# A change to a kernel

A Trainium2 kernel in raw Bass for eight cores. Each change is traced through the code before it is run; then its result is given, and at the end why.

## The inputs

From the reference program:

~~~python
D_MODEL = 1024
BATCH = 1
SEQ = 256
DEPTH = 1
PLE_DIM = 256
MOBA_HEADS = 8
MOBA_HEAD_DIM = 64
MOBA_BLOCK = 256
MOBA_TOPK = 3
MOBA_Q_CHUNK = 32
ROPE_THETA = 500000.0
PARTIAL_ROT = MOBA_HEAD_DIM // 4
MOBA_W = MOBA_HEADS * MOBA_HEAD_DIM
MLA_HEADS = 8
MLA_Q_LORA = 512
MLA_KV_LORA = 256
MLA_NOPE = 64
MLA_ROPE = 32
MLA_V = 64
MLA_QK = MLA_NOPE + MLA_ROPE
MLA_ROPE_THETA = 10000.0
ATTN_Q_BLOCK = 128
PEER_HEADS = 8
PEER_N_KEYS = 128
PEER_N_EXPERTS = PEER_N_KEYS * PEER_N_KEYS
PEER_KEY_DIM = 256
PEER_TOPK = 16
PEER_TOKEN_CHUNK = 128
N_BRANCH = 2
IN_SPLITS = [MOBA_W, 2 * MOBA_W, 3 * MOBA_W, 3 * MOBA_W + MLA_Q_LORA,
             3 * MOBA_W + MLA_Q_LORA + MLA_KV_LORA,
             3 * MOBA_W + MLA_Q_LORA + MLA_KV_LORA + MLA_ROPE,
             3 * MOBA_W + MLA_Q_LORA + MLA_KV_LORA + MLA_ROPE + D_MODEL]
IN_COLS = 3 * MOBA_W + MLA_Q_LORA + MLA_KV_LORA + MLA_ROPE + N_BRANCH * D_MODEL
DEEPNORM_ALPHA = (2.0 * DEPTH) ** 0.25
NEG_INF = -1e30
def setup_inputs(seed: int = 0) -> dict:
    key = jax.random.key(seed)
    ks = jax.random.split(key, 24)
    f32 = jnp.float32
    L, D = DEPTH, D_MODEL
    def nrm(k, shape, scale):
        return jax.random.normal(k, shape, f32) * scale
    return {
        "x": nrm(ks[0], (BATCH, SEQ, D), 1.0),
        "p": nrm(ks[1], (DEPTH, BATCH, SEQ, PLE_DIM), 1.0),
        "w_in": nrm(ks[2], (L, D, IN_COLS), D ** -0.5),
        "b_gates": nrm(ks[3], (L, N_BRANCH, D), 0.02),
        "mla_q_norm": 1.0 + nrm(ks[4], (L, MLA_Q_LORA), 0.02),
        "w_q_up": nrm(ks[5], (L, MLA_Q_LORA, MLA_HEADS * MLA_QK), MLA_Q_LORA ** -0.5),
        "mla_kv_norm": 1.0 + nrm(ks[6], (L, MLA_KV_LORA), 0.02),
        "w_kv_up": nrm(ks[7], (L, MLA_KV_LORA, MLA_HEADS * (MLA_NOPE + MLA_V)), MLA_KV_LORA ** -0.5),
        "w_branch_moba": nrm(ks[8], (L, MOBA_W, D), MOBA_W ** -0.5),
        "w_branch_mla": nrm(ks[9], (L, MLA_HEADS * MLA_V, D), (MLA_HEADS * MLA_V) ** -0.5),
        "w_out": nrm(ks[10], (L, D, D), D ** -0.5 * DEEPNORM_BETA),
        "ln1_g": 1.0 + nrm(ks[11], (L, D), 0.02),
        "ln1_b": nrm(ks[12], (L, D), 0.02),
        "peer_w_q": nrm(ks[13], (L, D, PEER_HEADS * PEER_KEY_DIM), D ** -0.5),
        "peer_sub_keys": nrm(ks[14], (L, PEER_HEADS, 2, PEER_N_KEYS, PEER_KEY_DIM // 2), (PEER_KEY_DIM // 2) ** -0.5),
        "peer_u": nrm(ks[15], (L, PEER_N_EXPERTS, D), D ** -0.5),
        "peer_v": nrm(ks[16], (L, PEER_N_EXPERTS, D), DEEPNORM_BETA),
        "w_ple_proj": nrm(ks[17], (L, PLE_DIM, D), PLE_DIM ** -0.5 * DEEPNORM_BETA),
        "w_ple_gate": nrm(ks[18], (L, D, D), D ** -0.5),
        "b_ple_gate": nrm(ks[19], (L, D), 0.02),
        "ln2_g": 1.0 + nrm(ks[20], (L, D), 0.02),
        "ln2_b": nrm(ks[21], (L, D), 0.02),
    }
def setup_inputs(seed=0):
    import zlib
    import numpy as np
    out = dict(_drawn_inputs(seed))
    spreads = {}
    factors = {'b_gates': 8.0,
     'mla_q_norm': 7.383,
     'mla_kv_norm': 5.68,
     'b_ple_gate': 30.446,
     'ln2_g': 8.792,
     'ln2_b': 8.126}
    for name, (base, spread) in spreads.items():
        noise = np.random.default_rng([zlib.crc32(name.encode()), seed]).standard_normal(out[name].shape)
        drawn = base * np.exp(spread * noise) if base else spread * noise
        out[name] = __import__('jax').numpy.asarray(drawn.astype(out[name].dtype))
    for name, factor in factors.items():
        out[name] = (out[name] * factor).astype(out[name].dtype)
    return out
~~~

## The kernel

This version passes the check below. Parts that the changes do not touch are left out, as marked.

~~~python
from contextlib import ExitStack
import numpy as np
import concourse.bass as bass
from concourse import mybir
CORES = 8
P = 128
D = 1024
T = 256
NT = T // P
KD = D // P
TC = T // CORES
Q = P // TC
DQ = D // Q
KQ = DQ // P
H = 8
DH = 64
ROT = DH // 4
QLORA, KVLORA, ROPE = 512, 256, 32
DQK = DH + ROPE
W = H * DH
Q0, K0, V0, CQ0, CKV0 = 0, W, 2 * W, 3 * W, 3 * W + QLORA
GATE0 = CKV0 + KVLORA + ROPE
CKR = KVLORA + ROPE
KL, KK, KW = QLORA // P, KVLORA // P, W // P
PH, NK, DKH, TK = 8, 128, 128, 16
HP = 2 * PH
HQ = HP // Q
PLE = 256
KP = PLE // P
EXPERTS = NK * NK
GATHERS = PH * TK // Q
SLOTS = 8
LATE = 2
EXPERTS_FROM = (0, TK // 2, TK)
PLE_EARLY = 3
WE = 4
HALVES = 2
HC = DQ // HALVES
PROJ_BANKS = (2, 6)
ROUTE_BANKS = ((4, 5, 6), (0, 1, 3))
ALPHA = 2.0 ** 0.25
LN_EPS, RMS_EPS = 1e-5, 1e-6
NEG = -1e30
LOWEST = -3.0e38
# ... lines 45 to 47 left out
ALU = mybir.AluOpType
ACT = mybir.ActivationFunctionType
AX_X = mybir.AxisListType.X
M_ID, M_TOK, M_IOTA, M_COLS = 0, P, P + TC, P + TC + TK
HEAD = KD * (T + CKR)
C_POS, C_ROPE = 0, 1
ROPE_W = ROT + ROPE
OWN = NT
C_QN = C_ROPE + (NT + 1) * ROPE_W
C_KVN = C_QN + KL
C_P = C_KVN + KK
C_COLS = C_P + KP * TC
R_GATE, R_LN1, R_PLE, R_LN2 = 0, 2, 4, 5
ROWS = 7
R_POS, R_SEL = ROWS * DQ, ROWS * DQ + T
ROW_CHUNKS = R_SEL // 512
KB = 1024
class Steps:
    def __init__(self, sem):
        self.sem = sem
        self.n = 0
    def done(self, ins):
        ins.then_inc(self.sem, 1)
        self.n += 1
    def wait(self, eng):
        eng.wait_ge(self.sem, self.n)
def memory(nc):
    m = {}
    base = -(-nc.sbuf_base // 32) * 32
    def put(name, shape, off, dt=F32):
        m[name] = nc.alloc_sbuf_tensor_at(name, shape, dt, offset=base + off)
        return off + -(-int(np.prod(shape[1:])) * 4 // 32) * 32
    a, b, c, d = 0, 32 * KB, 64 * KB, 84 * KB
    o = put("w_k", [P, KD, W], a)
    o = put("w_v", [P, KD, W], o)
    assert o <= b
    put("w_br", [P, 2 * KW, D], a)
    put("pwq1", [P, KD, D], a)
    o = put("w_q", [P, KD, W], b)
    o = put("w_cq", [P, KD, QLORA], o)
    assert o <= c
    put("w_gate1", [P, KD, D], b)
    put("pwq0", [P, KD, D], b)
    o = put("w_q_up", [P, KL, H * DQK], c)
    o = put("w_kv_up", [P, KK, 2 * W], o)
    assert o <= d
    o = put("subk", [P, HP, NK], c)
    put("w_ple_proj", [P, HALVES * KP, Q * HC], o)
    put("w_gate0", [P, KD, D], d)
    put("w_out1", [P, KD // 2, D], d)
    put("w_ple_gate", [P, KD, D], d)
    for s in range(SLOTS):
        half = SLOTS // 2
        put(f"uv{s}", [P, 2 * D], (b if s < half else a) + s % half * 2 * D * 4)
    o = put("made", [P, M_COLS], d + 32 * KB)
    o = put("steps", [P, P], o, I32)
    o = put("turns", [P, TC], o, I32)
    o = put("count", [P, TK], o, I32)
    o = put("rows", [P, ROWS, DQ], o)
    o = put("mask", [P, T], o)
    o = put("x_own", [P, DQ], o)
# ... lines 109 to 121 left out
    t = put("yT", [P, 2, P], t)
    t = put("sig", [P, 2, DQ], t)
    assert t <= keys + NT * W * 4
    r = put("pq", [P, HQ, DKH], keys)
# ... lines 126 to 172 left out
    o = put("hT", [P, KQ, P], o)
    o = put("w_out0", [P, KD // 2, D], o)
    assert base + o <= nc.sbuf_usable_end, (base + o, nc.sbuf_usable_end)
    head = m["head"][:, 0:HEAD].rearrange("p (k d) -> p k d", k=KD)
    m["xT"], m["w_ckv"], m["consts"] = head[:, :, 0:T], head[:, :, T:T + CKR], m["head"][:, HEAD:HEAD + C_COLS]
    return m
WIDE = ("w_k", "w_q", "w_v", "w_cq", "w_gate0", "w_gate1", "w_br", "w_out", "pwq0", "pwq1")
BLOCKS = ("w_ple_gate", "w_ple_proj")
GAP = 1024
HEAD_PARTS = (0, HEAD // 2, HEAD + C_COLS)
PIECES = {"head": 2, "rows4": 1, "w_k": 2, "w_q": 1, "w_v": 2, "w_cq": 1, "w_kv_up": 1, "w_q_up": 1,
          "w_gate0": 1, "w_gate1": 1, "w_br": 2, "w_out0": 2, "w_out1": 2, "subk": 1, "pwq0": 4, "pwq1": 4, "w_ple_gate": KD,
          "w_ple_proj": HALVES * KP}
SIGNALS = (
    "rows_full rows_ready x_own_full x_own_ready ckv_full k_full q_full cq_full cq_mean_full v_full ckvT_full krT_full kT_full qT_full cqT_full qup_full knT_full "
    "vm_full gate_full qmT_full scores_full probsT_full y_full yT_full branch_full mergedT_full mix_full mean_full "
    "var_full hT_full hrep_full pq_full pqT_full sims_full proj_full rT_full logits_full mean2_full var2_full "
    "ckv_squared cq_squared k_copied q_copied cq_copied krT_ready kT_ready qz_ready v_ready knT_ready vm_ready "
    "qm_split sig_ready probs_ready probsT_ready yT_ready mergedT_ready hT_ready hrep_ready pq_ready pqT_ready "
    "ckv_root cq_root std_ready std2_ready centred bias2_ready gate_exp gelu_ready ple_sig rT_even rT_odd "
    "zeroed steps_made consts_made ckv_ready k_roped q_roped ckvT_ready cqT_ready qm_roped nmax_ready gate_biased y_ready merged_ready "
    "mean_part var_part h_ready experts_ready gate_in dot_ready diag_ready r_ready mean2_part var2_part out_ready "
    "late_experts_ready out_written values_done dve_step").split()
def rope(nc, dve, dv, src, dst, tmp, table, heads, rot, done):
    half = rot // 2
    cos = table[:, 0:half].unsqueeze(1).to_broadcast([P, heads, half])
    sin = table[:, half:rot].unsqueeze(1).to_broadcast([P, heads, half])
    a, b = (tmp[:, i, 0:heads * rot].rearrange("p (h d) -> p h d", d=rot) for i in range(2))
    for part in (slice(0, half), slice(half, rot)):
        dv.done(nc.vector.tensor_tensor(a[:, :, part], src[:, :, part], cos, ALU.mult))
    dv.done(nc.vector.scalar_tensor_tensor(out=b[:, :, 0:half], in0=src[:, :, half:rot], scalar=-1.0, in1=sin, op0=ALU.mult,
                                           op1=ALU.mult))
    dv.done(nc.vector.tensor_tensor(b[:, :, half:rot], src[:, :, 0:half], sin, ALU.mult))
    dv.wait(dve)
    done.done(nc.vector.tensor_tensor(dst, a, b, ALU.add))
    done.wait(dve)
def program(nc, io):
# ... lines 210 to 213 left out
    pT = m["consts"][:, C_P:C_P + KP * TC].rearrange("p (k t) -> p k t", k=KP)
    rows, small = m["rows"], m["small"]
    ss, rs = small[:, 0:NT], small[:, NT:2 * NT]
    cq_ss, cq_rs = small[:, 4:5], small[:, 5:6]
    mx, nmx, den, rden = (small[:, 8 + 4 * i:12 + 4 * i] for i in range(4))
    sums, squares, root = (small[:, 32 + 2 * i:34 + 2 * i] for i in range(3))
    sums2, squares2, mean_neg, var_bias = small[:, 74:76], small[:, 76:78], small[:, 78:79], small[:, 79:80]
    nbest, total, inverse = small[:, 64:66], small[:, 66:68], small[:, 68:70]
    warm, rms_eps, ln_eps = small[:, 70:72], small[:, 72:73], small[:, 73:74]
    with ExitStack() as ctx:
        ps = [ctx.enter_context(nc.psum_tensor(f"bank{b}", [P, 512], F32)) for b in range(8)]
        s = {n: ctx.enter_context(nc.semaphore(n)) for n in SIGNALS}
        loaded = {n: [ctx.enter_context(nc.semaphore(f"{n}_piece{i}_in")) for i in range(count)] for n, count in PIECES.items()}
        v_in = [ctx.enter_context(nc.semaphore(f"late_v{i}_in")) for i in range(LATE)]
        uv_in = [ctx.enter_context(nc.semaphore(f"uv_slot{i}_in")) for i in range(SLOTS)]
        block = ctx.enter_context(nc.Block())
        def tile(bank, c, a, b):
            return ps[bank][c * TC:(c + 1) * TC, a:b]
        def cut(x, c):
            return x[:, c * TC:(c + 1) * TC]
        def arrived(eng, name, k=0):
            steps = m[name].shape[1] // PIECES[name]
            if k % steps == 0:
                eng.wait_ge(loaded[name][k // steps], 16)
        @block.sync
        def _(sp):
            def load(name, pieces=None):
                steps = m[name].shape[1] // PIECES[name]
                for i in range(PIECES[name]) if pieces is None else pieces:
                    k = slice(i * steps, (i + 1) * steps)
                    sp.dma_start(m[name][:, k], io[name][:, k]).then_inc(loaded[name][i], 16)
            for i in range(PIECES["head"]):
                part = slice(HEAD_PARTS[i], HEAD_PARTS[i + 1])
                sp.dma_start(m["head"][:, part], io["head"][:, part]).then_inc(loaded["head"][i], 16)
            for name in ("rows4", "w_k", "w_q", "w_cq", "w_v", "w_kv_up", "w_q_up", "w_gate0"):
                load(name)
            sp.wait_ge(s["cq_full"], 1)
            load("w_gate1")
            sp.wait_ge(s["v_full"], 1)
            load("w_br")
            load("w_out0")
            sp.wait_ge(s["qup_full"], 1)
            sp.wait_ge(s["vm_full"], NT)
            load("subk")
            sp.wait_ge(s["gate_full"], 1)
            load("w_out1")
            sp.wait_ge(s["gate_full"], 2)
            load("pwq0")
            sp.wait_ge(s["branch_full"], 2)
            load("pwq1")
            sp.wait_ge(s["mix_full"], 1)
            load("w_ple_gate", range(PLE_EARLY))
            sp.wait_ge(s["out_ready"], 1)
            sp.dma_start(io["out"], m["y_out"][:]).then_inc(s["out_written"], 16)
            sp.wait_ge(s["out_written"], 16)
        @block.gpsimd
        def _(pool):
            def gather(dst, table, index, arrived):
                pool.indirect_dma_start(out=dst, out_offset=None, in_=table, in_offset=bass.IndirectOffsetOnAxis(ap=index, axis=0)
                                        ).then_inc(arrived, 16)
            nc.gpsimd.iota(m["steps"][:], pattern=[[-1, P]], base=0, channel_multiplier=1)
            nc.gpsimd.iota(m["count"][:], pattern=[[1, TK]], base=0, channel_multiplier=0).then_inc(s["steps_made"], 1)
            for g in range(GATHERS - LATE):
                if g in EXPERTS_FROM:
                    pool.wait_ge(s["experts_ready"], EXPERTS_FROM.index(g) + 1)
                if g >= SLOTS:
                    pool.wait_ge(s["values_done"], g - SLOTS + 1)
                else:
                    pool.wait_ge(s["pq_full"], g // (SLOTS // 2) + 1)
                gather(m[f"uv{g % SLOTS}"][:], io["uv"], m["expert"][:, g:g + 1], uv_in[g % SLOTS])
            halves = io["uv"].rearrange("e (w d) -> (e w) d", w=2)
            pool.wait_ge(s["late_experts_ready"], 1)
            for w in range(2):
                for i in range(LATE):
                    g = GATHERS - LATE + i
                    pool.wait_ge(s["values_done"], g - SLOTS + 1)
                    gather(m[f"uv{g % SLOTS}"][:, w * D:(w + 1) * D], halves, m["half_row"][:, w, i:i + 1],
                           (uv_in[g % SLOTS], v_in[i])[w])
            for k in range(PLE_EARLY, KD):
                pool.dma_start(m["w_ple_gate"][:, k], io["w_ple_gate"][:, k]).then_inc(loaded["w_ple_gate"][k], 16)
            for k in range(HALVES * KP):
                pool.dma_start(m["w_ple_proj"][:, k], io["w_ple_proj"][:, k]).then_inc(loaded["w_ple_proj"][k], 16)
        @block.tensor
        def _(pe):
            def all_tokens(name, bank, full):
                cols = m[name].shape[2]
                for k in range(KD):
                    arrived(pe, name, k)
                    for n in range(NT):
                        last = nc.tensor.matmul(ps[bank + n][:, 0:cols], m["xT"][:, k, n * P:(n + 1) * P],
                                                m[name][:, k, :], start=(k == 0), stop=(k == KD - 1))
                last.then_inc(full, 1)
            def quartered(bank, at, cols, stationary, name, first=True, begin=0, steps=None, final=True):
                steps = m[name].shape[1] if steps is None else steps
                for k in range(steps):
                    arrived(pe, name, begin + k)
                    for c in range(Q):
                        last = nc.tensor.matmul(tile(bank, c, at, at + cols), stationary(k),
                                                m[name][:, begin + k, c * cols:(c + 1) * cols],
                                                start=(first and k == 0), stop=(final and k == steps - 1))
                return last
            def turn(bank, at, x, width=P):
                return nc.tensor.transpose(ps[bank][0:width, at:at + P], x, ident)
            own = lambda k: m["xT"][:, k, 0:TC]
            of = lambda x: lambda k: cut(m[x][:, k % KQ, :], k // KQ)
            for k in range(KD):
                if k % (KD // PIECES["head"]) == 0:
                    pe.wait_ge(loaded["head"][k // (KD // PIECES["head"])], 16)
                for n in range(NT):
                    last = nc.tensor.matmul(ps[n][:, 0:CKR], m["xT"][:, k, n * P:(n + 1) * P], m["w_ckv"][:, k, :],
                                            start=(k == 0), stop=(k == KD - 1))
            last.then_inc(s["ckv_full"], 1)
            arrived(pe, "rows4")
            for i in range(ROW_CHUNKS):
                nc.tensor.matmul(ps[4 + i][:, :], m["rows4"][:, R_SEL:R_SEL + P], m["rows4"][:, i * 512:(i + 1) * 512],
                                 start=True, stop=True).then_inc(s["rows_full"], 1)
            all_tokens("w_k", 2, s["k_full"])
            pe.wait_ge(s["consts_made"], 1)
            for k in range(KD):
                c, i = divmod(k, KQ)
                last = nc.tensor.matmul(tile(7, c, i * P, (i + 1) * P), own(k), ident, start=True, stop=True)
            last.then_inc(s["x_own_full"], 1)
            pe.wait_ge(s["ckv_ready"], NT)
            for k in range(KK):
                for n in range(NT):
                    last = turn(0, (k * NT + n) * P, m["ckv"][:, n, k * P:(k + 1) * P])
            last.then_inc(s["ckvT_full"], 1)
            for n in range(NT):
                last = turn(1, n * P, m["ckv"][:, n, KVLORA:CKR], ROPE)
            last.then_inc(s["krT_full"], 1)
            quartered(6, 0, P, own, "w_q").then_inc(s["q_full"], 1)
            pe.wait_ge(s["x_own_ready"], 1)
            quartered(7, 0, P, own, "w_cq").then_inc(s["cq_full"], 1)
            for n in range(NT):
                pe.wait_ge(s["k_roped"], n + 1)
                for c in range(KW):
                    last = turn(2 + n, c * P, m["k"][:, n, c * P:(c + 1) * P])
                last.then_inc(s["kT_full"], 1)
            pe.wait_ge(s["cq_copied"], 1)
            turn(7, P, m["cq"][:]).then_inc(s["cqT_full"], 1)
            pe.wait_ge(s["q_roped"], 1)
            turn(6, P, m["q"][:]).then_inc(s["qT_full"], 1)
            all_tokens("w_v", 4, s["v_full"])
            pe.wait_ge(s["kT_ready"], NT)
            pe.wait_ge(s["cq_squared"], 1)
            nc.tensor.matmul(ps[3][:, 0:1], m["avg"][:], cq_ss, start=True, stop=True).then_inc(s["cq_mean_full"], 1)
            arrived(pe, "w_kv_up")
            pe.wait_ge(s["ckvT_ready"], 1)
            pe.wait_ge(s["krT_ready"], 1)
            for c in range(KW):
                for k in range(KK):
                    last = nc.tensor.matmul(ps[c // 2][:, c % 2 * T:(c % 2 + 1) * T],
                                            m["w_kv_up"][:, k, c * P:(c + 1) * P], m["ckvT"][:, k, :],
                                            start=(k == 0), stop=(k == KK - 1))
                if c % 2:
                    last.then_inc(s["knT_full"], 1)
            pe.wait_ge(s["cq_root"], 1)
            for n in range(NT):
                for k in range(KK):
                    last = nc.tensor.matmul(ps[2 + n][:, 0:W], m["ckvT"][:, k, n * P:(n + 1) * P],
                                            m["w_kv_up"][:, k, W:2 * W], start=(k == 0), stop=(k == KK - 1))
                last.then_inc(s["vm_full"], 1)
            pe.wait_ge(s["cqT_ready"], 1)
            quartered(7, 2 * P, 2 * DQK, lambda k: cut(m["cqT"], k), "w_q_up").then_inc(s["qup_full"], 1)
            pe.wait_ge(s["qz_ready"], 1)
            pe.wait_ge(s["v_ready"], NT)
            for e in range(2):
                for c in range(Q):
                    last = nc.tensor.matmul(tile(4, c, e * T, (e + 1) * T), cut(m["qz"][:, e, :], c), m["kT"][:, c, :],
                                            start=True, stop=True)
            last.then_inc(s["scores_full"], 1)
            pe.wait_ge(s["vm_ready"], NT)
            quartered(2, 0, DQ, own, "w_gate0").then_inc(s["gate_full"], 1)
            pe.wait_ge(s["qm_roped"], 2)
            turn(7, 0, m["qm"][:, 0:P])
            for e in range(2):
                last = turn(7, (1 + e) * P, m["qm"][:, P + e * ROPE:P + (e + 1) * ROPE], ROPE)
            last.then_inc(s["qmT_full"], 1)
            pe.wait_ge(s["qm_split"], 1)
            pe.wait_ge(s["knT_ready"], 2)
            for e in range(2):
                for c in range(Q):
                    nc.tensor.matmul(tile(5, c, e * T, (e + 1) * T), cut(m["qnz"][:, e, :], c), m["knT"][:, c, :],
                                     start=True, stop=False)
                    last = nc.tensor.matmul(tile(5, c, e * T, (e + 1) * T), cut(m["qrT"][:, e, :], c), m["krT"][:],
                                            start=False, stop=True)
            last.then_inc(s["scores_full"], 1)
            for b in range(2):
                pe.wait_ge(s["probs_ready"], 2 * b + 2)
                for e in range(2):
                    for n in range(NT):
                        last = turn(6 + b, (e * NT + n) * P, m["probs"][:, 2 * b + e, n * P:(n + 1) * P])
                last.then_inc(s["probsT_full"], 1)
            quartered(3, 0, DQ, own, "w_gate1").then_inc(s["gate_full"], 1)
            for b, values in enumerate(("v", "vm")):
                pe.wait_ge(s["probsT_ready"], b + 1)
                for e in range(2):
                    for n in range(NT):
                        for c in range(Q):
                            h = 2 * c + e
                            last = nc.tensor.matmul(tile(b, c, e * DH, (e + 1) * DH), cut(m["probsT"][:, 2 * b + e, n, :], c),
                                                    m[values][:, n, h * DH:(h + 1) * DH], start=(n == 0), stop=(n == NT - 1))
                last.then_inc(s["y_full"], 1)
            for b in range(2):
                pe.wait_ge(s["y_ready"], 2 * b + 2)
                turn(b, P, m["y"][:, b, :]).then_inc(s["yT_full"], 1)
            for b in range(2):
                pe.wait_ge(s["yT_ready"], b + 1)
                quartered(4 + b, 0, DQ, lambda k: cut(m["yT"][:, b, :], k), "w_br", begin=b * KW, steps=KW).then_inc(s["branch_full"], 1)
            pe.wait_ge(s["merged_ready"], 1)
            for i in range(KQ):
                last = turn(6, i * P, m["z"][:, i * P:(i + 1) * P])
            last.then_inc(s["mergedT_full"], 1)
            pe.wait_ge(s["mergedT_ready"], 1)
            quartered(7, 0, DQ, of("mergedT"), "w_out0", final=False)
            quartered(7, 0, DQ, lambda k: of("mergedT")(KD // 2 + k), "w_out1", first=False).then_inc(s["mix_full"], 1)
            pe.wait_ge(s["mean_part"], 1)
            nc.tensor.matmul(ps[0][:, 0:1], m["avg"][:], sums[:, 0:1], start=True, stop=True).then_inc(s["mean_full"], 1)
            pe.wait_ge(s["var_part"], 1)
            nc.tensor.matmul(ps[0][:, 2:3], m["avg"][:], squares[:, 0:1], start=True, stop=True).then_inc(s["var_full"], 1)
            pe.wait_ge(s["h_ready"], 1)
            for i in range(KQ):
                last = turn(1, i * P, m["h"][:, i * P:(i + 1) * P])
            last.then_inc(s["hT_full"], 1)
            def repeat(c):
                nc.tensor.matmul(ps[(2, 7)[c // 2]][:, c % 2 * DQ:(c % 2 + 1) * DQ], m["select"][:, c].rearrange("p j t -> p (j t)"),
                                 m["h"][:], start=True, stop=True).then_inc(s["hrep_full"], 1)
            repeat(0)
            pe.wait_ge(s["hT_ready"], 1)
            for e, (pq, turned, sims) in enumerate(ROUTE_BANKS):
                quartered(pq, 0, 2 * DKH, of("hT"), f"pwq{e}").then_inc(s["pq_full"], 1)
                pe.wait_ge(s["pq_ready"], e + 1)
                for i in range(2):
# ... lines 447 to 460 left out
            for c in range(Q):
                nc.tensor.matmul(tile(4, c, 0, DQ), cut(ident, c), rows[:, R_PLE, :], start=True, stop=False)
            for g in range(GATHERS):
                pe.wait_ge(s["diag_ready"], g + 1)
# ... lines 465 to 475 left out
            pe.wait_ge(s["rT_odd"], 1)
            quartered(4, 0, DQ, of("rT"), "w_ple_gate", first=False).then_inc(s["logits_full"], 1)
            for i in range(HALVES):
                for k in range(KP):
# ... lines 480 to 485 left out
            for i in range(HALVES):
                first, final = i == 0, i == HALVES - 1
                pe.wait_ge(s["mean2_part"], i + 1)
                mean = nc.tensor.matmul(ps[0][:, 0:1], m["avg"][:], sums2[:, i:i + 1], start=first, stop=final)
                if final:
                    mean.then_inc(s["mean2_full"], 1)
                pe.wait_ge(s["var2_part"], i + 1)
                square = nc.tensor.matmul(ps[3][:, 0:1], m["avg"][:], squares2[:, i:i + 1], start=first, stop=final)
            square.then_inc(s["var2_full"], 1)
        @block.scalar
        def _(act):
            def copy(dst, src):
                return nc.scalar.activation(dst, src, ACT.Copy)
            def spread(i, z, centred, var_part, var_full, std_ready):
                nc.scalar.activation(warm[:, 0:1], ident[:, 0:1], ACT.Sqrt)
                act.wait_ge(centred, 1)
                nc.scalar.activation(m["squared"][:], z, ACT.Square, accum_out=squares[:, i:i + 1]).then_inc(var_part, 1)
                act.wait_ge(var_full, 1)
                nc.scalar.activation(root[:, i:i + 1], ps[0][:, 2:3], ACT.Sqrt, bias=ln_eps).then_inc(std_ready, 1)
            act.wait_ge(s["ckv_full"], 1)
            for n in range(NT):
                nc.scalar.activation(m["sig"][:, n, :], ps[n][:, 0:KVLORA], ACT.Square,
                                     accum_out=ss[:, n:n + 1]).then_inc(s["ckv_squared"], 1)
            act.wait_ge(s["zeroed"], 1)
            act.wait_ge(s["ckv_squared"], NT)
            nc.scalar.activation(rs, ss, ACT.Sqrt, bias=rms_eps, scale=1.0 / KVLORA).then_inc(s["ckv_root"], 1)
            for i in range(ROW_CHUNKS):
                act.wait_ge(s["rows_full"], i + 1)
                chunk = rows[:].rearrange("p r d -> p (r d)")[:, i * 512:min((i + 1) * 512, ROWS * DQ)]
                copy(chunk, ps[4 + i][:, 0:chunk.shape[1]]).then_inc(s["rows_ready"], 1)
            act.wait_ge(s["k_full"], 1)
# ... lines 517 to 532 left out
            for e in range(2):
                r = slice(e * DH, (e + 1) * DH)
                last = copy(m["qz"][r, e, :], ps[6][r, P:2 * P])
            last.then_inc(s["qz_ready"], 1)
            act.wait_ge(s["v_full"], 1)
            for n in range(NT):
# ... lines 539 to 544 left out
            for n in range(NT):
                act.wait_ge(s["vm_full"], n + 1)
                copy(m["vm"][:, n, :], ps[2 + n][:, 0:W]).then_inc(s["vm_ready"], 1)
            act.wait_ge(s["qmT_full"], 1)
            for e in range(2):
# ... lines 550 to 562 left out
            for b in range(2):
                act.wait_ge(s["gate_biased"], b + 1)
                nc.scalar.activation(m["sig"][:, b, :], m["sig"][:, b, :], ACT.Sigmoid).then_inc(s["sig_ready"], 1)
            act.wait_ge(s["mergedT_full"], 1)
            copy(m["mergedT"][:].rearrange("p i t -> p (i t)"), ps[6][:, 0:DQ]).then_inc(s["mergedT_ready"], 1)
# ... lines 568 to 601 left out
        def _(dve):
            dv = Steps(s["dve_step"])
            ckv_ready, k_roped, q_roped, qm_roped = (Steps(x) for x in (s["ckv_ready"], s["k_roped"], s["q_roped"], s["qm_roped"]))
            def table(which, rot):
                o = C_ROPE + which * ROPE_W + (0 if rot == ROT else ROT)
                return m["consts"][:, o:o + rot]
            def scale_and_shift(i, z, gain, std_ready, out, done):
                dv.done(nc.vector.tensor_tensor(out, z, rows[:, gain, :], ALU.mult))
                dve.wait_ge(std_ready, 1)
                dv.done(nc.vector.reciprocal(root[:, i:i + 1], root[:, i:i + 1]))
                dv.wait(dve)
                nc.vector.scalar_tensor_tensor(out=out, in0=out, scalar=root[:, i:i + 1], in1=rows[:, gain + 1, :],
                                               op0=ALU.mult, op1=ALU.add).then_inc(done, 1)
            nc.vector.memset(rms_eps, RMS_EPS)
            nc.vector.memset(ln_eps, LN_EPS)
# ... lines 617 to 619 left out
            dve.wait_ge(s["steps_made"], 1)
            dv.done(nc.vector.tensor_scalar(ident, m["steps"][:], 0, None, ALU.is_equal))
            dv.done(nc.vector.tensor_copy(iota16, m["count"][:]))
            dv.done(nc.vector.tensor_scalar(m["turns"][:], m["steps"][:, 0:TC], TC - 1, None, ALU.bitwise_and))
            dv.wait(dve)
            dv.done(nc.vector.tensor_scalar(tok, m["turns"][:], 0, None, ALU.is_equal))
            dv.wait(dve)
            nc.vector.tensor_copy(m["select"][:], ident.rearrange("p (c t) -> p c t", c=Q).unsqueeze(2).to_broadcast([P, Q, Q, TC]))
            nc.vector.tensor_scalar(m["avg"][:].rearrange("p (j t) -> p j t", j=Q), tok.unsqueeze(1).to_broadcast([P, Q, TC]),
                                    1.0 / D, None, ALU.mult)
            dve.wait_ge(loaded["head"][1], 16)
            dve.wait_ge(s["rows_ready"], ROW_CHUNKS)
            nc.vector.tensor_scalar(m["mask"][:], ps[3 + ROW_CHUNKS][:, R_POS % 512:R_POS % 512 + T],
                                    m["consts"][:, C_POS:C_POS + 1], NEG, ALU.is_gt, ALU.mult).then_inc(s["consts_made"], 1)
            dve.wait_ge(s["ckv_root"], 1)
            dv.done(nc.vector.reciprocal(rs, rs))
            dv.wait(dve)
            for n in range(NT):
                dv.done(nc.vector.tensor_scalar(m["ckv"][:, n, 0:KVLORA], ps[n][:, 0:KVLORA], rs[:, n:n + 1], None, ALU.mult))
                rope(nc, dve, dv, ps[n][:, KVLORA:CKR].unsqueeze(1), m["ckv"][:, n, KVLORA:CKR].unsqueeze(1), m["rope_tmp"],
                     table(n, ROPE), 1, ROPE, ckv_ready)
            for n in range(NT):
                dve.wait_ge(s["k_copied"], n + 1)
                x = m["k"][:, n, :].rearrange("p (h d) -> p h d", d=DH)[:, :, 0:ROT]
                rope(nc, dve, dv, x, x, m["rope_tmp"], table(n, ROT), H, ROT, k_roped)
            dve.wait_ge(s["ckvT_full"], 1)
            nc.vector.tensor_tensor(m["ckvT"][:], ps[0][:, :].rearrange("p (k t) -> p k t", t=T),
                                    m["consts"][:, C_KVN:C_KVN + KK].unsqueeze(2).to_broadcast([P, KK, T]),
                                    ALU.mult).then_inc(s["ckvT_ready"], 1)
            dve.wait_ge(s["q_copied"], 1)
            x = m["q"][:].rearrange("p (h d) -> p h d", d=DH)[:, :, 0:ROT]
            rope(nc, dve, dv, x, x, m["rope_tmp"], table(OWN, ROT), 2, ROT, q_roped)
            dve.wait_ge(s["cq_root"], 1)
            dv.done(nc.vector.reciprocal(cq_rs, cq_rs))
            dve.wait_ge(s["cqT_full"], 1)
            nc.vector.tensor_tensor(m["cqT"][:].rearrange("p (c t) -> p c t", c=Q),
                                    ps[7][:, P:2 * P].rearrange("p (c t) -> p c t", c=Q),
                                    m["consts"][:, C_QN:C_QN + KL].unsqueeze(2).to_broadcast([P, KL, TC]),
                                    ALU.mult).then_inc(s["cqT_ready"], 1)
            dv.wait(dve)
            dve.wait_ge(s["qup_full"], 1)
            qm_roped.done(nc.vector.tensor_scalar(m["qm"][:], ps[7][:, 2 * P:2 * P + 2 * DQK], cq_rs, None, ALU.mult))
            qm_roped.wait(dve)
            x = m["qm"][:, P:2 * DQK].rearrange("p (e d) -> p e d", e=2)
            rope(nc, dve, dv, x, x, m["rope_tmp"], table(OWN, ROPE), 2, ROPE, qm_roped)
            for i in range(4):
                b, e = divmod(i, 2)
                dve.wait_ge(s["scores_full"], b + 1)
                dv.done(nc.vector.tensor_tensor_reduce(
                    out=m["probs"][:, i, :], in0=ps[4 + b][:, e * T:(e + 1) * T], in1=m["mask"][:],
                    scale=(DH ** -0.5, DQK ** -0.5)[b], scalar=LOWEST, op0=ALU.add, op1=ALU.max, accum_out=mx[:, i:i + 1]))
                dv.wait(dve)
                nc.vector.tensor_scalar(nmx[:, i:i + 1], mx[:, i:i + 1], -1.0, None, ALU.mult).then_inc(s["nmax_ready"], 1)
            dve.wait_ge(s["gate_full"], 1)
            nc.vector.tensor_tensor(m["sig"][:, 0, :], ps[2][:, 0:DQ], rows[:, R_GATE, :], ALU.add).then_inc(s["gate_biased"], 1)
            dve.wait_ge(s["probs_ready"], 4)
            dv.done(nc.vector.reciprocal(rden, den))
            dv.wait(dve)
            for b in range(2):
                dve.wait_ge(s["y_full"], b + 1)
                for e in range(2):
                    i = 2 * b + e
                    nc.vector.tensor_scalar(m["y"][:, b, e * DH:(e + 1) * DH], ps[b][:, e * DH:(e + 1) * DH],
                                            rden[:, i:i + 1], None, ALU.mult).then_inc(s["y_ready"], 1)
            dve.wait_ge(s["gate_full"], 2)
            nc.vector.tensor_tensor(m["sig"][:, 1, :], ps[3][:, 0:DQ], rows[:, R_GATE + 1, :], ALU.add).then_inc(s["gate_biased"], 1)
            for b in range(2):
                dve.wait_ge(s["sig_ready"], b + 1)
                dve.wait_ge(s["branch_full"], b + 1)
                dv.done(nc.vector.tensor_tensor(m["sig"][:, b, :], ps[4 + b][:, 0:DQ], m["sig"][:, b, :], ALU.mult))
            dv.wait(dve)
            nc.vector.tensor_tensor(m["z"][:], m["sig"][:, 0, :], m["sig"][:, 1, :], ALU.add).then_inc(s["merged_ready"], 1)
            dve.wait_ge(s["mix_full"], 1)
            nc.vector.scalar_tensor_tensor(out=m["z"][:], in0=m["x_own"][:], scalar=ALPHA, in1=ps[7][:, 0:DQ], op0=ALU.mult,
                                           op1=ALU.add, accum_out=sums[:, 0:1]).then_inc(s["mean_part"], 1)
            dve.wait_ge(s["mean_full"], 1)
            nc.vector.tensor_scalar(m["z"][:], m["z"][:], ps[0][:, 0:1], None, ALU.subtract).then_inc(s["centred"], 1)
            dve.wait_ge(s["centred"], 1)
            scale_and_shift(0, m["z"][:], R_LN1, s["std_ready"], m["h"][:], s["h_ready"])
            def top16(pairs):
                for src, _, vals, _ in pairs:
                    dv.done(nc.vector.max(vals[:, 0:8], src))
                dv.wait(dve)
                for src, rest, vals, idx in pairs:
                    dv.done(nc.vector.match_replace(rest, vals[:, 0:8], src, LOWEST))
                    dv.done(nc.vector.max_index(idx[:, 0:8], vals[:, 0:8], src))
                dv.wait(dve)
                for _, rest, vals, _ in pairs:
                    dv.done(nc.vector.max(vals[:, 8:16], rest))
                dv.wait(dve)
                for _, rest, vals, idx in pairs:
                    dv.done(nc.vector.max_index(idx[:, 8:16], vals[:, 8:16], rest))
                dv.wait(dve)
            def name_experts(e, lo, hi):
# ... lines 714 to 725 left out
                dv.wait(dve)
                dv.done(nc.vector.tensor_reduce(m["key"][:, e, :, these], eq, AX_X, ALU.add))
                dv.wait(dve)
                nc.vector.scalar_tensor_tensor(out=m["expert"][:, e * TK + lo:e * TK + hi], in0=m["key"][:, e, 0, these],
                                               scalar=float(NK), in1=m["key"][:, e, 1, these], op0=ALU.mult,
                                               op1=ALU.add).then_inc(s["experts_ready"], 1)
            for e in range(2):
                dve.wait_ge(s["sims_full"], e + 1)
# ... lines 734 to 738 left out
                dv.done(nc.vector.tensor_tensor(m["cand"][:, e, :].rearrange("p (a b) -> p a b", a=TK),
                                                m["topv"][:, 2 * e, :].unsqueeze(2).to_broadcast(grid),
                                                m["topv"][:, 2 * e + 1, :].unsqueeze(1).to_broadcast(grid), ALU.add))
                dv.wait(dve)
                cand, cand2, best, bpos = m["cand"][:, e, :], m["cand2"][:, e, :], m["best"][:, e, :], m["bpos"][:, e, :]
# ... lines 744 to 758 left out
            dv.done(nc.vector.scalar_tensor_tensor(out=m["expert_last"][:], in0=m["key"][:, 1, 0, last], scalar=float(NK),
                                                   in1=m["key"][:, 1, 1, last], op0=ALU.mult, op1=ALU.add))
            dv.wait(dve)
            dv.done(nc.vector.tensor_scalar(m["half_row"][:, 0, :], m["expert_last"][:], 2.0, None, ALU.mult))
            nc.vector.tensor_scalar(m["half_row"][:, 1, :], m["expert_last"][:], 2.0, 1.0, ALU.mult,
                                    ALU.add).then_inc(s["late_experts_ready"], 1)
            nc.vector.tensor_scalar(nbest, m["best"][:, :, 0], -1.0, None, ALU.mult).then_inc(s["gate_in"], 1)
            dve.wait_ge(s["gate_exp"], 1)
# ... lines 767 to 772 left out
            def diagonal(g):
                dve.wait_ge(s["gelu_ready"], g + 1)
                if g >= WE:
                    dve.wait_ge(s["values_done"], g - WE + 1)
                nc.vector.tensor_scalar(m["w_diag"][:, g % WE, :], tok, m["act_gelu"][:, g:g + 1], m["gates"][:, g:g + 1],
                                        ALU.mult, ALU.mult).then_inc(s["diag_ready"], 1)
# ... lines 779 to 790 left out
            nc.vector.scalar_tensor_tensor(out=m["r"][:], in0=m["h"][:], scalar=ALPHA, in1=ps[7][:, 0:DQ],
                                           op0=ALU.mult, op1=ALU.add).then_inc(s["r_ready"], 1)
            dve.wait_ge(s["rT_full"], 2)
            nc.vector.tensor_copy(m["rT"][:, 1, :], ps[5][:, 0:P]).then_inc(s["rT_odd"], 1)
            dve.wait_ge(s["ple_sig"], 1)
            dve.wait_ge(s["r_ready"], 1)
            for i in range(HALVES):
# ... lines 798 to 801 left out
                nc.vector.scalar_tensor_tensor(out=m["z2"][:, half], in0=m["z2"][:, half], scalar=1.0, in1=m["r"][:, half],
                                               op0=ALU.mult, op1=ALU.add, accum_out=sums2[:, i:i + 1]).then_inc(s["mean2_part"], 1)
            dve.wait_ge(s["mean2_full"], 1)
            dv.done(nc.vector.tensor_scalar(mean_neg, ps[0][:, 0:1], -1.0, None, ALU.mult))
            dv.wait(dve)
            nc.vector.scalar_tensor_tensor(out=var_bias, in0=ps[0][:, 0:1], scalar=mean_neg, in1=ln_eps, op0=ALU.mult,
                                           op1=ALU.add).then_inc(s["bias2_ready"], 1)
            dve.wait_ge(s["mean2_part"], HALVES)
            dv.done(nc.vector.scalar_tensor_tensor(out=m["y_out"][:], in0=m["z2"][:], scalar=ps[0][:, 0:1], in1=rows[:, R_LN2, :],
                                                   op0=ALU.subtract, op1=ALU.mult))
            dve.wait_ge(s["std2_ready"], 1)
            dv.done(nc.vector.reciprocal(root[:, 1:2], root[:, 1:2]))
            dv.wait(dve)
            nc.vector.scalar_tensor_tensor(out=m["y_out"][:], in0=m["y_out"][:], scalar=root[:, 1:2], in1=rows[:, R_LN2 + 1, :],
                                           op0=ALU.mult, op1=ALU.add).then_inc(s["out_ready"], 1)
def token_order(core):
    return np.roll(np.arange(T), -core * TC)
def constants(core):
    c = np.zeros((P, C_P), np.float32)
    order = token_order(core)
    own = np.tile(order[:TC], Q)
    c[:, C_POS] = own
    for n, pos in enumerate([order[:P], order[P:], own]):
        o = C_ROPE + n * ROPE_W
        for rot, theta in ((ROT, 500000.0), (ROPE, 10000.0)):
# ... lines 827 to 832 left out
def kernel(**inputs):
# ... lines 834 to 836 left out
    def tall(w):
        return w.reshape(-1, P, w.shape[1]).transpose(1, 0, 2)
# ... lines 839 to 841 left out
    kv_up = i["w_kv_up"][0].reshape(KVLORA, H, 2, DH).transpose(0, 2, 1, 3)
    pwq = tall(i["peer_w_q"][0]).reshape(P, KD, Q, 2, 2 * DKH)
    ple_proj = tall(i["w_ple_proj"][0]).reshape(P, KP, Q, HALVES, HC).transpose(0, 3, 1, 2, 4)
    row = [i["b_gates"][0][0], i["b_gates"][0][1]] + [i[n][0] for n in ("ln1_g", "ln1_b", "b_ple_gate", "ln2_g", "ln2_b")]
    shared = {
# ... lines 847 to 849 left out
        "w_v": tall(w_in[:, V0:V0 + W]),
        "w_gate0": tall(w_in[:, GATE0:GATE0 + D]),
        "w_gate1": tall(w_in[:, GATE0 + D:GATE0 + 2 * D]),
        "w_q_up": tall(q_up.reshape(QLORA, H * DQK)),
        "w_kv_up": tall(kv_up.reshape(KVLORA, 2 * W)),
        "w_br": np.concatenate([tall(i["w_branch_moba"][0]), tall(i["w_branch_mla"][0])], axis=1),
        "w_out": tall(i["w_out"][0]),
        "pwq0": pwq[:, :, :, 0].reshape(P, KD, D),
        "pwq1": pwq[:, :, :, 1].reshape(P, KD, D),
        "subk": i["peer_sub_keys"][0].reshape(HP, NK, DKH).transpose(2, 0, 1),
        "w_ple_proj": ple_proj.reshape(P, HALVES * KP, Q * HC),
        "w_ple_gate": tall(i["w_ple_gate"][0]),
        "uv": np.concatenate([i["peer_u"][0], i["peer_v"][0]], axis=1),
    }
    rows = np.stack(row).reshape(ROWS, Q, DQ).transpose(1, 0, 2).reshape(Q, ROWS * DQ)
    groups = np.repeat(np.eye(Q, dtype=np.float32), TC, axis=1)
    norms = [i["mla_q_norm"][0].reshape(KL, P).T, i["mla_kv_norm"][0].reshape(KK, P).T]
# ... lines 867 to 873 left out
    for core in range(CORES):
# ... lines 875 to 878 left out
        own = {"head": np.concatenate([head, const, tall(i["p"][0, 0][t].T).reshape(P, KP * TC)], axis=1),
               "rows4": np.concatenate([rows, np.tile(token_order(core).astype(np.float32), (Q, 1)), groups], axis=1)}
        feeds.append({f"{n}_dram": np.ascontiguousarray(a) for n, a in {**shared, **own}.items()})
    nc = bacc.Bacc("TRN2", target_bir_lowering=False, num_devices=1)
    io = {}
    for name, a in feeds[0].items():
# ... lines 885 to 887 left out
        ap = nc.dram_tensor(name, a.shape, mybir.dt.from_np(a.dtype), kind="ExternalInput").ap()
# ... lines 889 to 893 left out
    for half in range(2):
        io[f"w_out{half}"] = io["w_out"][:, half * KD // 2:(half + 1) * KD // 2]
    io["out"] = nc.dram_tensor("out_dram", (P, DQ), F32, kind="ExternalOutput").ap()
    program(nc, io)
# ... lines 898 to 901 left out
~~~

## The check

Each version is built for the chip and then run in the instruction-level simulator with its race detector on. The run must end, and the outputs must be finite and agree with the reference within bounds. A version can fail by a data race, a semaphore race, a deadlock, NaN or inf, wrong values, a read of memory that it has not written, or a refusal by the build. The simulator fills memory that was never written with NaN and refuses most reads of bytes that still belong to an earlier tile.

## Change 1, to the kernel above

~~~diff
--- before.py
+++ after.py
@@ -249,9 +249,9 @@
                 load(name)
             sp.wait_ge(s["cq_full"], 1)
             load("w_gate1")
+            load("w_out0")
             sp.wait_ge(s["v_full"], 1)
             load("w_br")
-            load("w_out0")
             sp.wait_ge(s["qup_full"], 1)
             sp.wait_ge(s["vm_full"], NT)
             load("subk")
@@ -354,6 +354,7 @@
             pe.wait_ge(s["q_roped"], 1)
             turn(6, P, m["q"][:]).then_inc(s["qT_full"], 1)
             all_tokens("w_v", 4, s["v_full"])
+            quartered(6, 2 * P, DQ, own, "w_gate0").then_inc(s["gate_full"], 1)
             pe.wait_ge(s["kT_ready"], NT)
             pe.wait_ge(s["cq_squared"], 1)
             nc.tensor.matmul(ps[3][:, 0:1], m["avg"][:], cq_ss, start=True, stop=True).then_inc(s["cq_mean_full"], 1)
@@ -382,13 +383,13 @@
                     last = nc.tensor.matmul(tile(4, c, e * T, (e + 1) * T), cut(m["qz"][:, e, :], c), m["kT"][:, c, :],
                                             start=True, stop=True)
             last.then_inc(s["scores_full"], 1)
-            pe.wait_ge(s["vm_ready"], NT)
-            quartered(2, 0, DQ, own, "w_gate0").then_inc(s["gate_full"], 1)
             pe.wait_ge(s["qm_roped"], 2)
             turn(7, 0, m["qm"][:, 0:P])
             for e in range(2):
                 last = turn(7, (1 + e) * P, m["qm"][:, P + e * ROPE:P + (e + 1) * ROPE], ROPE)
             last.then_inc(s["qmT_full"], 1)
+            pe.wait_ge(s["vm_ready"], NT)
+            quartered(3, 0, DQ, own, "w_gate1", steps=KD // 2, final=False)
             pe.wait_ge(s["qm_split"], 1)
             pe.wait_ge(s["knT_ready"], 2)
             for e in range(2):
@@ -398,13 +399,15 @@
                     last = nc.tensor.matmul(tile(5, c, e * T, (e + 1) * T), cut(m["qrT"][:, e, :], c), m["krT"][:],
                                             start=False, stop=True)
             last.then_inc(s["scores_full"], 1)
+            quartered(3, 0, DQ, lambda k: own(KD // 2 + k), "w_gate1", first=False, begin=KD // 2,
+                      steps=KD // 2).then_inc(s["gate_full"], 1)
+            pe.wait_ge(s["gate_biased"], 1)
             for b in range(2):
                 pe.wait_ge(s["probs_ready"], 2 * b + 2)
                 for e in range(2):
                     for n in range(NT):
                         last = turn(6 + b, (e * NT + n) * P, m["probs"][:, 2 * b + e, n * P:(n + 1) * P])
                 last.then_inc(s["probsT_full"], 1)
-            quartered(3, 0, DQ, own, "w_gate1").then_inc(s["gate_full"], 1)
             for b, values in enumerate(("v", "vm")):
                 pe.wait_ge(s["probsT_ready"], b + 1)
                 for e in range(2):
@@ -662,6 +665,8 @@
             qm_roped.wait(dve)
             x = m["qm"][:, P:2 * DQK].rearrange("p (e d) -> p e d", e=2)
             rope(nc, dve, dv, x, x, m["rope_tmp"], table(OWN, ROPE), 2, ROPE, qm_roped)
+            dve.wait_ge(s["gate_full"], 1)
+            nc.vector.tensor_tensor(m["sig"][:, 0, :], ps[6][:, 2 * P:2 * P + DQ], rows[:, R_GATE, :], ALU.add).then_inc(s["gate_biased"], 1)
             for i in range(4):
                 b, e = divmod(i, 2)
                 dve.wait_ge(s["scores_full"], b + 1)
@@ -670,8 +675,6 @@
                     scale=(DH ** -0.5, DQK ** -0.5)[b], scalar=LOWEST, op0=ALU.add, op1=ALU.max, accum_out=mx[:, i:i + 1]))
                 dv.wait(dve)
                 nc.vector.tensor_scalar(nmx[:, i:i + 1], mx[:, i:i + 1], -1.0, None, ALU.mult).then_inc(s["nmax_ready"], 1)
-            dve.wait_ge(s["gate_full"], 1)
-            nc.vector.tensor_tensor(m["sig"][:, 0, :], ps[2][:, 0:DQ], rows[:, R_GATE, :], ALU.add).then_inc(s["gate_biased"], 1)
             dve.wait_ge(s["probs_ready"], 4)
             dv.done(nc.vector.reciprocal(rden, den))
             dv.wait(dve)
~~~

### Trace

1. The hunks, in order.
   - SP: `load("w_out0")` moves ahead of the `v_full` wait.
   - PE: the gate0 product moves from bank 2 to bank 6 columns 256:512, straight after `all_tokens("w_v", 4, ...)`.
   - PE: the `vm_ready` wait moves below `qmT_full`, and gate1 is split into two halves of 4 k-steps in bank 3.
   - PE: the second half of gate1 raises `gate_full`, a `gate_biased >= 1` wait is added before the probs transposes, and the old gate1 line goes.
   - DVE: the gate0 bias add moves before the score loop and reads `ps[6][:, 2 * P:2 * P + DQ]`.

2. `w_out0`. Its DMA now needs only `cq_full >= 1`. It is placed after `hT` by `o = put("w_out0", ...)`. What else shares those bytes lies in the omitted part of memory, so nothing is charged here. The later loads keep their waits: `w_br` over `w_k`/`w_v` still follows `v_full`.

3. Is w_gate0 present and intact? It is loaded before SP's first wait, and `arrived` waits for its single piece at k=0. `w_out1` overwrites region d only after `gate_full >= 1`, raised by gate0's last matmul. Matmuls complete in order, so all 32 gate0 matmuls are done by then.

4. Bank 6, earlier users. Rows chunk 2 goes there first; `consts_made` follows `rows_ready >= 4`, so that read is over. Then q fills columns 0:128 and is copied before `q_roped`. Then `turn(6, P, m["q"][:])` writes 128:256 and raises `qT_full`.

5. Who reads that transpose? ACT does: `last = copy(m["qz"][r, e, :], ps[6][r, P:2 * P])` for e=0 on partitions 0:64 and e=1 on 64:128, ending in `qz_ready`. These copies cannot precede the transpose whose data they take.

6. What does PE wait for between that transpose and gate0? `all_tokens("w_v", ...)` has only `arrived` waits on two DMA pieces, and `quartered(6, ...)` has only the w_gate0 DMA. Neither DMA depends on ACT. `pe.wait_ge(s["qz_ready"], 1)` stands much later, before the bank 4 scores; the `kT_ready` and `cq_squared` waits also come after gate0.

7. Do disjoint columns save it? Gate0 writes 256:512 and ACT reads 128:256, so no byte is shared. Both are in the 2 KiB bank 6, however, and gate0's c = 0..3 tiles cover all four quadrants. The Trainium skill's PSUM page says two engines on one bank × quadrant collide whichever bytes they touch, and asks for semaphores by bank. The 16 w_v matmuls in between give ACT time, but time is not an order. This is a PE write against an ACT read that no semaphore orders.

8. Bits in bank 6. Gate0's first matmul per quadrant clears that bank's bits. The q sum is already finished, and its transpose is only data, which a clear leaves alone. No value fault comes from this.

9. Gate0's consumer. DVE waits `gate_full >= 1` before reading bank 6. PE's next bank 6 write is the b=0 probs transpose, after `pe.wait_ge(s["gate_biased"], 1)`. That side is ordered; it is the ACT side that has no counterpart.

10. Gate1 halves. The first runs k=0..3 with start at k=0 and no stop. The second has `first=False`, begin=4, stationary own(4..7), stop at k=3. `arrived` waits at index 0 only, since w_gate1 is one piece of 8 steps. The scores between them write bank 5, so bank 3 keeps its partial sums. Bank 3's readers are done: `cq_root` covers the mean and `vm_ready >= 2` the vm copies. `pwq0` waits for `gate_full >= 2`.

11. Can it stall? DVE's bias add needs gate0, issued long before, and the qm rope. PE's `gate_biased >= 1` therefore depends on nothing behind it. The moved `vm_ready` needs ACT's copies, whose `vm_full` increments precede it. `gate_full` goes 1 then 2 by PE alone, `gate_biased` 1 then 2 by DVE alone, so each count has one meaning.

12. `sig[:, 0]`. The DVE add is an fp32 PSUM input plus an SBUF row into SBUF, which is legal. `sig` lies in the keys area; the k transposes preceded gate0 on PE, so `gate_full` covers them. Omitted lines hide its other neighbours.

13. Weighing. Accumulation, counts and weight buffers trace clean. The unordered pair is gate0's bank 6 write against the qz copies, present on every schedule as a missing edge, though a detector comparing only bytes or actual overlap could miss it. The forecast is a report of a PSUM bank conflict on bank 6.

Verdict before the run: it fails with a data race (chance of passing: 17 in 100).

### Result

The version failed with a data race.

~~~text
PsumBankConflict: PSUM bank conflict (core 0): PE WRITE(bank6) and the earlier Activation READ(bank6) both use PSUM bank 6, partitions 0-31, and nothing orders them: the earlier instruction is Activation instruction #17 and engine PE is only synchronized with Activation instructions through #14.
Prior Instruction I-1138 : ACT Activation wait:S[qT_full]>=1 out=[dt.float32@qz_120_set:[[256, 64], [1, 128]]] in=[dt.float32@bank6_set+128:[[512, 64], [1, 128]], 0, 1, 0] func=ActivationFunctionType.Copy 
Current Instruction I-496 :  PE Matmult wait:S[w_gate0_piece0_in]>=16 out=[dt.float32@bank6_set+256:[[512, 32], [1, 256]]] in=[dt.float32@w_gate0_61_set:[[8192, 128], [1, 256]], dt.float32@head_82_set:[[4567, 128], [1, 32]]] start_tensor_calc=True stop_tensor_calc=False tile_size=(128, 32) tile_position=(0, 0) 
~~~

## Trying a fix

Step 6 found this: the PE write is gate0's first bank 6 matmul, and Activation #17 is the e=0 qz copy, with PE synchronized only through #14. Gate0 needs `qz_ready >= 1`; placing both after the cq mean avoids withholding `cq_mean_full` from ACT.

~~~diff
--- before.py
+++ after.py
@@ -355,8 +355,9 @@
             turn(6, P, m["q"][:]).then_inc(s["qT_full"], 1)
             all_tokens("w_v", 4, s["v_full"])
-            quartered(6, 2 * P, DQ, own, "w_gate0").then_inc(s["gate_full"], 1)
             pe.wait_ge(s["kT_ready"], NT)
             pe.wait_ge(s["cq_squared"], 1)
             nc.tensor.matmul(ps[3][:, 0:1], m["avg"][:], cq_ss, start=True, stop=True).then_inc(s["cq_mean_full"], 1)
+            pe.wait_ge(s["qz_ready"], 1)
+            quartered(6, 2 * P, DQ, own, "w_gate0").then_inc(s["gate_full"], 1)
             arrived(pe, "w_kv_up")
             pe.wait_ge(s["ckvT_ready"], 1)
~~~

The increment sits on ACT's last qz copy, so the wait puts both bank 6 reads before gate0. `qT_full`, `v_full` and `cq_mean_full` are already raised, and the qz copies likely need nothing later from PE. No count changes. The main remaining risk is a second fault in left-out memory lines: the earlier `w_out0` load or the earlier `sig` write could meet a neighbour that is still live. Chance of passing: 83 in 100.

The patched version passed the check.

The run confirms that `qz_ready >= 1` before gate0 closes the report and that the new place causes no stall; the patched version was not run on a chip. The patch cures the fault. On PE, gate0 now also follows the `kT_ready` and `cq_squared` waits and the cq mean, none of which bank 6 itself asks for. Whether those two waits hold PE any longer than `qz_ready` does depends on left-out lines. The wait directly before gate0 where change 1 put it, straight after the w_v product, would order the same pair, provided nothing ahead of the qz copies on ACT waits for `cq_mean_full`. The forecast's "likely" about what those copies need, and its neighbours for `w_out0` and `sig`, rested on left-out lines.

## Why change 1 failed

The deciding rule is bank × quadrant, which the Trainium skill's PSUM page states: two engines need an order there even when their columns are disjoint. In the passing kernel gate0 went to bank 2, and the next PE write to bank 6, the b=0 probs transposes, followed the `qz_ready` wait. One increment on the second qz copy covers both, because ScalarE is strict FIFO.

On a chip an actual overlap raises `PSUM_COLLISION` and can corrupt the read. Sixteen matmuls in between make it less likely but do not forbid it (not run).

The trace in hindsight. The forecast was right. Step 6 decided it, and step 7 supplied the rule, which the message confirms. Steps 6 and 7 hold. The result settles step 13's doubt whether the detector compares only bytes. The patched version's pass supports steps 3 and 9 to 11 within the check, with gate0 issued a little later than they traced it. Steps 2 and 12 left neighbours in the omitted memory lines open, and the same pass raises no fault there.

To carry over. When a matmul moves into a PSUM bank × quadrant that another engine also reads or writes, check that waits order the two accesses, directly or through a chain; disjoint columns and intervening matmuls give no order.
